# A change to a kernel

A Trainium2 kernel in Tile. Each change is traced through the code before it is run; then its result is given, and at the end why.

## The inputs

From the reference program:

~~~python
D_MODEL = 1024
BATCH = 1
SEQ = 512
DEPTH = 2
DEC_BATCH = 8
DEC_SEQ = 16
PAST_LEN = 256
CHUNK = 64
N_PREV_CHUNKS = 8
WINDOW = N_PREV_CHUNKS * CHUNK
BAND = (N_PREV_CHUNKS + 1) * CHUNK
N_HEADS = 8
HEAD_DIM = 64
ATTN_W = N_HEADS * HEAD_DIM
CONV_W = 512
CONV_K = 3
REL_CLIP = 128
N_REL = 2 * REL_CLIP + 1
D_FF = 2816
EPS = 1e-6
NEG_INF = -1e30
IN_COLS = 3 * CONV_W + 3 * ATTN_W + 2 * D_MODEL
kernel_name = "hybrid_shortconv_chunkband_macaron_step"
_drawn_inputs = setup_inputs
def setup_inputs(seed: int = 0) -> dict:
    key = jax.random.key(seed)
    ks = jax.random.split(key, 24)
    f32 = jnp.float32
    kv_rows = min(WINDOW, PAST_LEN)
    def nrm(k, shape, scale):
        return jax.random.normal(k, shape, f32) * scale
    def gain(k, shape):
        return 1.0 + 0.02 * jax.random.normal(k, shape, f32)
    return {
        "x_prompt": nrm(ks[0], (BATCH, SEQ, D_MODEL), 1.0),
        "x_sample": nrm(ks[1], (DEC_BATCH, DEC_SEQ, D_MODEL), 1.0),
        "cache_k": nrm(ks[2], (DEPTH, DEC_BATCH, kv_rows, N_HEADS, HEAD_DIM), 1.0),
        "cache_v": nrm(ks[3], (DEPTH, DEC_BATCH, kv_rows, N_HEADS, HEAD_DIM), 1.0),
        "state_conv": nrm(ks[4], (DEPTH, DEC_BATCH, CONV_K - 1, CONV_W), 1.0),
        "norm_ffn1": gain(ks[5], (DEPTH, D_MODEL)),
        "w_ffn1_gu": nrm(ks[6], (DEPTH, D_MODEL, 2 * D_FF), D_MODEL ** -0.5),
        "w_ffn1_down": nrm(ks[7], (DEPTH, D_FF, D_MODEL), D_FF ** -0.5),
        "norm_mix": gain(ks[8], (DEPTH, D_MODEL)),
        "w_in": nrm(ks[9], (DEPTH, D_MODEL, IN_COLS), D_MODEL ** -0.5),
        "b_gate": nrm(ks[10], (DEPTH, 2 * D_MODEL), 0.02),
        "w_conv": nrm(ks[11], (DEPTH, CONV_K, CONV_W), CONV_K ** -0.5),
        "rel_bias": nrm(ks[12], (DEPTH, N_HEADS, N_REL), 0.1),
        "w_conv_out": nrm(ks[13], (DEPTH, CONV_W, D_MODEL), CONV_W ** -0.5),
        "w_attn_out": nrm(ks[14], (DEPTH, ATTN_W, D_MODEL), ATTN_W ** -0.5),
        "w_o": nrm(ks[15], (DEPTH, D_MODEL, D_MODEL), D_MODEL ** -0.5),
        "norm_ffn2": gain(ks[16], (DEPTH, D_MODEL)),
        "w_ffn2_gu": nrm(ks[17], (DEPTH, D_MODEL, 2 * D_FF), D_MODEL ** -0.5),
        "w_ffn2_down": nrm(ks[18], (DEPTH, D_FF, D_MODEL), D_FF ** -0.5),
        "norm_final": gain(ks[19], (D_MODEL,)),
    }
def setup_inputs(seed=0):
    import zlib
    import numpy as np
    out = dict(_drawn_inputs(seed))
    spreads = {}
    factors = {'norm_ffn1': 3.304,
     'b_gate': 29.241,
     'rel_bias': 20.466,
     'norm_ffn2': 5.412,
     'norm_final': 8.049}
    for name, (base, spread) in spreads.items():
        noise = np.random.default_rng([zlib.crc32(name.encode()), seed]).standard_normal(out[name].shape)
        drawn = base * np.exp(spread * noise) if base else spread * noise
        out[name] = __import__('jax').numpy.asarray(drawn.astype(out[name].dtype))
    for name, factor in factors.items():
        out[name] = (out[name] * factor).astype(out[name].dtype)
    return out
~~~

## The kernel

This version passes the check below. Parts that the changes do not touch are left out, as marked.

~~~python
from contextlib import ExitStack
import numpy as np
import concourse.bass as bass
import concourse.tile as tile
from concourse import mybir
from concourse._compat import with_exitstack
from concourse.masks import make_identity
F32 = mybir.dt.float32
F32R = mybir.dt.float32r
AF = mybir.ActivationFunctionType
ALU = mybir.AluOpType
PSUM = bass.MemoryType.PSUM
P = 128
D = 1024
L = 2
SEQ = 512
NB = 8
TS = 16
T = SEQ + NB * TS
HT = T // 2
PAST = 256
H = 8
HD = 64
AW = H * HD
CW = 512
FF = 2816
KT = D // P
FT = FF // P
FH = FT // 2
CT = CW // P
CHUNK = 64
CLIP = 128
CH = 1024
EPS = 1e-6
NEG = -1e30
USEG = 2 + TS
NP = KT // 2
NT = T // P
FFNS = {"a0": ((4, 4, 4, 4, 4, 2), 4), "b0": ((2, 4, 4, 4, 8), 0),
        "a1": ((4, 4, 4, 4, 4, 2), 0), "b1": ((3, 4, 4, 4, 4, 3), 0)}
PARTS = slice(0, 3 * P), slice(3 * P, T)
TURNS = (
    ("r0d1", "g3e1", "g3e2", "g3e2", "g3e2"), ("g0e3", "g1e2", "g1e3", "g1e3", "g1e3"),
    ("g2e3", "g2e4", "g2e7", "g2e7", "g2e7"), ("g0e3", "g0e4", "g0e7", "g0e7", "g0e7"),
)
ROWS = (1, 2)
XT4, XN6, XT7, X21, X22, X11, XT5 = range(7)
UW = 2 + SEQ + NB * USEG
O_G1, O_GM, O_G2, O_GF = 0, L * KT, 2 * L * KT, 3 * L * KT
O_BG = O_GF + KT
O_WC = O_BG + L * 2 * KT
O_ST = O_WC + L * 3 * CT
NSM = O_ST + L * CT * NB * 2
def chunk_at(name, j):
    at = 0
    for n in FFNS[name][0]:
        if j < at + n:
            return at, n
        at += n
def by_seven(name, j):
    at, n = chunk_at(name, j)
    return n == 4 and at >= FFNS[name][1] and at + n < FT
def ffn_order(name):
    chunks, plain = FFNS[name]
    out, held, j0 = [], [], 0
    for n in chunks:
        ms = list(range(KT)) if held else []
        step = max(2, -(-KT // n))
        for j in range(j0, j0 + n):
            out.append(("std" if j < plain else "gu", j))
            if ms and by_seven(name, held[0]):
                for _ in range((ROWS if n > 2 else (1, 1)).count(j - j0)):
                    out.append(("rows", (ms[:4], held)))
                    ms = ms[4:]
            elif ms:
                out.append(("down", [(m, held) for m in ms[:step]]))
                ms = ms[step:]
        held = list(range(j0, j0 + n))
        j0 += n
    return out + [("cut", None)] + [("down", [(m, held)]) for m in range(KT)]
def mixer_order():
    mix = lambda *rows: ("mix", rows)
    out = [("v", None)] + [mix(("q", p), ("k", p)) for p in range(AW // P)]
    for c in range(0, CT, 2):
        out += [mix(("C", c + i), ("V", c + i)) for i in range(2)] + [mix(("B", c), ("B", c + 1))]
    gates = [mix(("g", m), ("g", m + 1)) for m in range(0, 2 * KT, 2)]
    out += gates[:2] + [("co", m) for m in range(4)]
    for i, g in enumerate(gates[2:]):
        name, m = ("co", 4 + 2 * i) if i < 2 else ("ao", 2 * i - 4)
        out += [g, (name, m), (name, m + 1)]
    return out + [("o", m) for m in range(KT)]
def kinds():
    out = []
    def plain(n):
        out.extend([8] * (n // 8) + [n % 8] * (n % 8 > 0))
    def ffn(name):
        held = 0
        for what, a in ffn_order(name):
            if what == "gu":
                plain(held)
                held = 0
                out.append("gu")
            elif what == "std":
                held += 2 * KT
            elif what == "cut":
                plain(held)
                held = 0
            elif what == "rows":
                plain(held)
                held = 0
                out.append("gu")
            else:
                held += sum(len(js) for _, js in a)
        plain(held)
    for l in range(L):
        ffn(f"a{l}")
        held = 0
        for what, _ in mixer_order():
            if what == "mix":
                plain(held)
                held = 0
                out.append("mix")
            else:
                held += {"v": KT * AW // P, "o": KT}.get(what, CT)
        plain(held)
        ffn(f"b{l}")
    return out
def two(ps):
    return ps[:, :, :HT]
def halves(t):
    return t.rearrange("p (a b) -> p a b", a=2)
@with_exitstack
def trunk(ctx: ExitStack, tc: tile.TileContext, xin, wst, small, pbias, samplebias, kcache, vcache,
          yout, ko, vo, co):
    nc = tc.nc
    PE, DVE, ACT, POOL, SP = nc.tensor, nc.vector, nc.scalar, nc.gpsimd, nc.sync
    cp = ctx.enter_context(tc.tile_pool(name="cp", bufs=1))
    xp = ctx.enter_context(tc.tile_pool(name="xp", bufs=1))
    hp = ctx.enter_context(tc.tile_pool(name="hp", bufs=KT))
    wp = ctx.enter_context(tc.tile_pool(name="wp", bufs=3))
    tp = ctx.enter_context(tc.tile_pool(name="tp", bufs=4))
    sp = ctx.enter_context(tc.tile_pool(name="sp", bufs=2))
    ps = ExitStack()
    banks = {}
    def layout(name, pairs):
        ps.close()
        banks.clear()
        for tag, n in (("acc", 2 * pairs), ("pr", 4 - 4 * pairs), ("att", 4)):
            if n:
                banks[tag] = ps.enter_context(
                    tc.tile_pool(name=f"{tag}{name}", bufs=n, space=PSUM, reuse_waits="tile"))
    ORDERED = {mybir.EngineType.PE, mybir.EngineType.DVE, mybir.EngineType.Activation}
    def acc(name):
        return banks["acc"].tile([P, 2, 512], F32, tag="acc", name=name)
    def att(name):
        return banks["att"].tile([P, 512], F32, tag="att", name=name)
    def pr(name):
        return banks["pr"].tile([P, 512], F32, tag="pr", name=name)
    def tmp(name):
        return tp.tile([P, UW], F32, tag="t", name=name)[:, :T]
    def split(hi, lo, src):
        ACT.copy(hi, src)
        DVE.tensor_tensor(out=lo, in0=src, in1=hi.bitcast(F32), op=ALU.subtract)
    slabs, n = [], 0
    for kind in kinds():
        if kind in ("gu", "mix"):
            slabs += [(kind, n, i) for i in range(4)]
            n += 2
        else:
            slabs.append(("plain", n, kind * P))
            n += 1
    assert n == wst.shape[0]
    raws, ready = [], []
    sums, pool, spool = {}, [None], [None]
    def load(i):
        while len(raws) <= i:
            n = len(raws)
            raw = wp.tile([P, CH], F32, tag="raw", name=f"raw{n}", bufs=3)
            raws.append(raw)
            SP.dma_start(raw, wst[n])
        return raws[i]
    def add(out, a, b):
        DVE.tensor_tensor(out=out, in0=a, in1=b, op=ALU.add)
    h1, h2 = slice(0, CH // 2), slice(CH // 2, CH)
    whole = slice(0, CH)
    sources = {}
    def source(i):
        if i >= len(slabs):
            return None
        if i not in sources:
            kind, n, arg = slabs[i]
            ra = load(n)
            if kind == "plain":
                sources[i] = [(ra, slice(0, arg))]
            elif arg == 0:
                sources[i] = [(ra, whole)]
            else:
                rb = load(n + 1)
                if arg == 1 and kind == "gu":
                    st = sums[n] = pool[0].tile([P, CH], F32, tag="s65", name=f"s65_{n}", bufs=1)
                    add(st[:, h2], rb[:, h1], rb[:, h2])
                    add(st[:, h1], st[:, h2], ra[:, h1])
                    sources[i] = [(st, whole)]
                elif arg == 1:
                    flush()
                    st = sums[n] = spool[0].tile([P, CH // 2], F32, tag="s6", name=f"s6_{n}", bufs=1)
                    add(ra[:, h1], ra[:, h1], rb[:, h1])
                    add(st, ra[:, h1], rb[:, h2])
                    add(rb[:, h1], rb[:, h1], rb[:, h2])
                    sources[i] = [(st, h1), (rb, h1)]
                elif arg == 2:
                    if kind == "gu":
                        add(ra[:, h1], ra[:, h1], rb[:, h1])
                    add(ra[:, h2], sums.pop(n)[:, h1], ra[:, h2])
                    sources[i] = [(ra, whole)]
                else:
                    sources[i] = [(rb, h2)]
        return sources[i]
    pending = []
    def prep(i):
        if i < len(ready) or i >= len(slabs):
            return
        assert i == len(ready)
        parts = source(i)
        hi = wp.tile([P, CH], F32R, tag="whi", name=f"whi{i}", bufs=3)
        lo = wp.tile([P, CH], F32R, tag="wlo", name=f"wlo{i}", bufs=3)
        ready.append((hi, lo))
        o = 0
        for src, c in parts:
            d = slice(o, o + c.stop - c.start)
            o = d.stop
            ACT.copy(hi[:, d], src[:, c])
            pending.append((lo[:, d], src[:, c], hi[:, d]))
    def flush():
        for lo, src, hi in pending:
            DVE.tensor_tensor(out=lo, in0=src, in1=hi.bitcast(F32), op=ALU.subtract)
        pending.clear()
    used = [0]
    def slab(hold=False):
        flush()
        i = used[0]
        used[0] += 1
        while len(ready) < min(i + 2, len(slabs)):
            prep(len(ready))
            flush()
        prep(i + 2)
        if not hold:
            flush()
        return ready[i], slabs[i]
    def ahead():
        source(len(ready))
    def begin():
        prep(used[0] + 2)
    def quiet():
        used[0] += 1
        return ready[used[0] - 1]
    def chunk():
        return slab()[0]
    hold = [False]
    class Tiles:
        def __init__(self):
            self.cur = None
            self.at = self.n = 0
        def take(self):
            if self.at == self.n:
                self.cur, (kind, _, width) = slab(hold[0])
                assert kind == "plain"
                self.at, self.n = 0, width // P
            j = self.at
            self.at += 1
            return tuple(c[:, j * P : (j + 1) * P] for c in self.cur)
    tiles = Tiles()
    def soon():
        return tc.high_priority(offset=300)
    def multiply(ps, ws, xs, first, last):
        (wh, wl), (xh, xl) = ws, xs
        for j, (w, x) in enumerate(((wh, xh), (wh, xl), (wl, xh))):
            for a in range(2):
                PE.matmul(ps[:, a, :HT], w, x[:, a * HT : (a + 1) * HT],
                          start=first and j == 0, stop=last and j == 2)
    def steps(ps, ops, at=()):
        n = len(ops)
        for k, (xh, xl) in enumerate(ops):
            if k in at:
                at[k]()
            multiply(ps, tiles.take(), (xh, xl), k == 0, k == n - 1)
            yield
    def product(ps, ops, at=()):
        for _ in steps(ps, ops, at):
            pass
    def block(ps, s, half, ops, ks, start, stop):
        for kp in ks:
            w = [z[:, (half * NP + kp) * P : (half * NP + kp + 1) * P] for z in s]
            xh, xl = ops(kp)
            for j, (a, b) in enumerate(((w[0], xh), (w[0], xl), (w[1], xh))):
                PE.matmul(ps, a, b, start=start and kp == 0 and j == 0,
                          stop=stop and kp == NP - 1 and j == 2, skip_group_check=True)
    sm = cp.tile([P, NSM], F32, name="sm")
    ACT.dma_start(sm, small)
    ident = cp.tile([P, P], F32, name="ident")
    make_identity(nc, ident)
    ones = cp.tile([P, P], F32, name="ones")
    POOL.memset(ones, 1.0)
    epst = cp.tile([P, 1], F32, name="epst")
    POOL.memset(epst, EPS)
    early = cp.tile([P, 1], F32, name="early")
    less = cp.tile([P, L * KT], F32, name="less")
    POOL.tensor_scalar(out=less, in0=sm[:, O_GM : O_GM + L * KT], scalar1=-1.0, scalar2=None, op0=ALU.mult)
    x = [xp.tile([P, T], F32, name=f"x{k}") for k in range(KT)]
    for k in range(KT):
        SP.dma_start(x[k], xin[:, k, :])
        if k == 0:
            raws.append(wp.tile([P, CH], F32, tag="raw", name="raw0", bufs=3))
# ... lines 314 to 316 left out
    def norm(name, goff, ssum):
        out = []
        for k in range(KT):
            g = sm[:, goff + k : goff + k + 1]
            hi = hp.tile([P, T], F32R, tag="hhi", name=f"hhi{name}_{k}")
            lo = hp.tile([P, T], F32R, tag="hlo", name=f"hlo{name}_{k}")
# ... lines 323 to 334 left out
        st.caps = sp.tile([P, T], F32, tag="rr", name=f"caps{name}", bufs=2)
        st.rr = sp.tile([P, T], F32, tag="rr", name=f"rr{name}", bufs=2)
        def sums():
            st.sums([ssum], st.bank)
            st.roots()
            st.turn(ssum, st.r)
        def spread():
            for a in range(2):
                c = slice(a * HT, (a + 1) * HT)
                ps = pr(f"nbc{name}_{a}")[:, :HT]
                PE.matmul(ps, ones, ssum[:, c], start=True, stop=True)
                ACT.copy(st.rr[:, c], ps)
        return out, st, (sums, spread)
    class Stats:
        def __init__(self, name):
            self.name = name
            self.s = sp.tile([P, NT], F32, tag="nrms", name=f"nrms{name}", bufs=3)
            self.r = sp.tile([P, NT], F32, tag="ninv", name=f"ninv{name}", bufs=2)
        def sums(self, parts, ps):
            self.ps = ps
            for c in range(NT):
                for i, z in enumerate(parts):
                    PE.matmul(ps[:, c : c + 1], z[:, c * P : (c + 1) * P], ones[:, 0:1],
                              start=i == 0, stop=i == len(parts) - 1)
        def roots(self):
            ACT.activation(self.s, self.ps[:, :NT], AF.Sqrt, bias=epst[:, 0:1], scale=1.0 / D)
            DVE.reciprocal(self.r, self.s)
        def turn(self, out, r):
            n = out.shape[1] // P
            DVE.tensor_tensor(out=out.rearrange("p (c t) -> p c t", c=n),
                              in0=ident.unsqueeze(1).to_broadcast([P, n, P]),
                              in1=r.unsqueeze(2).to_broadcast([P, n, P]), op=ALU.mult)
    def scaled(out, ps, rr):
        DVE.tensor_tensor(out=halves(out), in0=two(ps), in1=halves(rr), op=ALU.mult)
    class Expand(Stats):
        def __init__(self, fp, name, goff, prev):
            super().__init__(name)
            self.fp, self.goff, self.prev = fp, goff, prev
            self.ssum = fp.tile([P, T], F32, tag="ssum", name=f"ssum{name}", bufs=1)
            self.rho = fp.tile([P, T], F32, tag="rho", name=f"rho{name}", bufs=1)
            self.ops, self.late = [], []
            self.sq = self.rest = self.rr = None
            self.known = False
        def final(self, m, square=True):
            kp, odd = divmod(m, 2)
            n = f"{self.name}_{kp}"
            if not odd:
                self.E = self.fp.tile([P, 3, HT], F32, name=f"xe{n}", tag="even", bufs=1)
                hi = self.fp.tile([P, 7, HT], F32R, name=f"xhi{n}", tag=f"xhi{kp}")
                lo = self.fp.tile([P, 7, HT], F32R, name=f"xlo{n}", tag=f"xlo{kp}")
                self.ops.append((hi, lo))
            else:
                O = self.fp.tile([P, 5, HT], F32, name=f"xo{n}", tag="odd", bufs=1)
            E = self.E
# ... lines 389 to 393 left out
            B = O[:, 3:5] if odd else E[:, 0:3:2]
# ... lines 395 to 413 left out
                def rest():
                    ACT.copy(hi[:, 0:3], O[:, 0:3])
                    self.late.append((lo[:, 0:3], O[:, 0:3], hi[:, 0:3]))
                    if end:
                        self.flush()
# ... lines 419 to 425 left out
        def flush(self):
            for lo, src, hi in self.late:
                DVE.tensor_tensor(out=lo, in0=src, in1=hi.bitcast(F32), op=ALU.subtract)
            self.late.clear()
        def weights(self, m):
            if m == KT - 3:
                source(used[0] + 3)
            elif m == KT - 1:
                self.flush()
                ahead()
                flush()
                begin()
        def square(self, m):
            if m == 0:
                ACT.activation(self.ssum, x[0], AF.Square)
            else:
                self.sq = tmp(f"sq{self.name}_{m}")
                ACT.activation(self.sq, x[m], AF.Square)
        def add(self):
            if self.sq is not None:
                add(self.ssum, self.ssum, self.sq)
            self.sq = None
        def total(self, ps):
            self.sums([self.ssum], ps)
        def root(self):
            ACT.activation(self.s, self.ps[:, :NT], AF.Sqrt, bias=epst[:, 0:1], scale=1.0 / D)
        def diagonal(self):
            DVE.reciprocal(self.r, self.s)
            if self.prev is not None:
                DVE.tensor_tensor(out=self.r, in0=self.r, in1=self.prev.s, op=ALU.mult)
            self.turn(self.ssum, self.r)
        def spread(self, ps):
            for a in range(2):
                c = slice(a * HT, (a + 1) * HT)
                PE.matmul(ps[a], ones, self.ssum[:, c], start=True, stop=True)
            for a in range(2):
                ACT.copy(self.rho[:, a * HT : (a + 1) * HT], ps[a])
            ACT.activation(early, epst, AF.Silu)
            self.known = True
        def inverse(self):
            self.rr = sp.tile([P, T], F32, tag="rr", name=f"rr{self.name}", bufs=2)
            DVE.tensor_tensor(out=self.rr, in0=self.rho, in1=self.prev.rr, op=ALU.mult)
    def opening(fp, name, goff, n, put, tails):
# ... lines 469 to 471 left out
        whi, wlo = (wp.tile([P, CH], F32R, tag=f"w{t}", name=f"w{t}0", bufs=3) for t in ("hi", "lo"))
        ready.append((whi, wlo))
        for k in range(KT):
            g = sm[:, goff + k : goff + k + 1]
            hi = hp.tile([P, T], F32R, tag="hhi", name=f"hhi{name}_{k}")
            lo = hp.tile([P, T], F32R, tag="hlo", name=f"hlo{name}_{k}")
# ... lines 478 to 490 left out
        def out(i):
# ... lines 492 to 500 left out
            u = tmp(f"u{name}_{j}") if j > 1 else sp.tile([P, T], F32, tag="rr", name=f"u{name}_{j}", bufs=2)
# ... lines 502 to 507 left out
        def begun():
            ex.total(att(f"nps{name}"))
            ex.root()
            ex.diagonal()
        at = {2: {4: begun}, 3: {1: lambda: ex.spread([att(f"nbc{name}_{a}")[:, :HT] for a in range(2)])}}
# ... lines 513 to 542 left out
        def parts(j, u):
            hi = hp.tile([P, T], F32R, tag="hhi", name=f"ahi{name}_{j}")
            lo = hp.tile([P, T], F32R, tag="hlo", name=f"alo{name}_{j}")
            split(hi, lo, u)
            put(j, (hi, lo))
# ... lines 548 to 552 left out
        def new(i):
            return bank(f"m{i}{n}")[:, :HT]
        def mul(ps, s, half, x, start):
            for ks in (range(NP // 2), range(NP // 2, NP)):
                block(ps, s, half, x, ks, start, True)
                yield
        def weights():
            with tc.high_priority(offset=150):
                return chunk()
# ... lines 562 to 588 left out
    def gate_up(fp, n, ex, first, turned, tails, put, j, pair, later, at):
        pa, pb, pc = (att(f"p{i}{n}")[:, :HT] for i in "abc")
        def cap(name):
            return fp.tile([P, 2, HT], F32, tag="cap", name=f"{name}{n}", bufs=5)
        def mul(ps, s, half, x, ks, start, stop):
            block(ps, s, half, lambda kp: tuple(z[:, x] for z in ex.ops[kp]), ks, start, stop)
        def spot(name):
            step(later, f"g{at}{name}")
# ... lines 597 to 633 left out
            def third():
                mul(pc, s2, 1, X22, every, False, True)
                add(u[:, t2], pc, u2)
# ... lines 637 to 690 left out
        def tail(weights=True):
# ... lines 692 to 694 left out
            hi = hp.tile([P, T], F32R, tag="hhi", name=f"ahi{n}")
            lo = hp.tile([P, T], F32R, tag="hlo", name=f"alo{n}")
# ... lines 697 to 708 left out
    class Pair:
        def __init__(self, fp, name, i, later, spots):
            self.fp, self.name, self.i, self.later, self.spots = fp, name, i, later, spots
            self.E, self.X, self.done = None, {}, 0
        def product(self, n, u, g, hi, lo):
            if self.E is None:
                z = self.E = self.fp.tile([P, 3, HT], F32, name=f"de{n}", tag="even", bufs=1)
# ... lines 716 to 718 left out
            else:
                z = self.O = self.fp.tile([P, 5, HT], F32, name=f"do{n}", tag="odd", bufs=1)
# ... lines 721 to 728 left out
        def low(self, lo, hi, z):
            DVE.tensor_tensor(out=lo, in0=z, in1=hi.bitcast(F32), op=ALU.subtract)
        def keep(self, kinds, hi, lo):
            for i, kind in enumerate(kinds):
                c = slice(i * HT, (i + 1) * HT)
                self.X[kind] = hi[:, c], lo[:, c]
        def rest(self):
            E, O = self.E, self.O
# ... lines 737 to 741 left out
            hi, lo = (hp.tile([P, T], F32R, tag=f"h{i}", name=f"t{i}{self.name}") for i in ("hi", "lo"))
# ... lines 743 to 747 left out
            hi, lo = (self.fp.tile([P, HT], F32R, tag=f"t4{i}{self.i}", name=f"t4{i}{self.name}", bufs=1)
# ... lines 749 to 754 left out
    def step(later, place):
        for p in later:
            while p.done < 5 and p.spots[p.done] == place:
                next(p.work)
                p.done += 1
    def down_rows(fp, n, ms, pairs, tails, later):
        A, B = (acc(f"d{i}{n}") for i in "ab")
# ... lines 762 to 765 left out
        def mul(ps, s, half, kind, start):
            for u in range(2):
                for i, pair in enumerate(pairs):
                    kp = half * NP + 2 * u + i
                    wh, wl = (z[:, kp * P : (kp + 1) * P] for z in s)
                    xh, xl = pair.X[kind]
                    for j, (w, y) in enumerate(((wh, xh), (wh, xl), (wl, xh))):
                        PE.matmul(ps[u], w, y, start=start and i == 0 and j == 0,
                                  stop=i == 1 and j == 2, skip_group_check=True)
        def place(name):
            step(later, f"r{int(second)}{name}")
        def tail():
            for t in tails:
                t(False)
            tails.clear()
        def stage(name, ps, scale=0.5):
            z = fp.tile([P, 2, HT], F32, tag="cap", name=f"{name}{n}", bufs=5)
            if ps is A:
                ACT.activation(z, two(A), AF.Copy, scale=scale)
            else:
                for u in range(2):
                    ACT.activation(z[:, u], ps[u], AF.Copy, scale=scale)
            return z
        def send(z, r, cols):
            for u in range(2):
                POOL.dma_start(x[ms[2 * u + r]][:, cols], z[:, u], accum_op=ALU.add)
        def take(ps, r, cols, scale=0.5):
            for u in range(2):
                xs = x[ms[2 * u + r]][:, cols]
                DVE.scalar_tensor_tensor(out=xs, in0=ps[u], scalar=scale, in1=xs, op0=ALU.mult, op1=ALU.add)
# ... lines 796 to 832 left out
    def ffn(name, fp, ex, goff, after, end=False):
        act, tails, later, pairs = {}, [], [], {}
        first_two = FFNS[name][0][-1] == 4
        nxt = None
        chunks, plain = FFNS[name]
        last = FT - chunks[-1]
        hold[0] = True
        mode = ExitStack()
        free = min(j for j in range(FT) if by_seven(name, j)) + 2
        def order(engines):
            mode.close()
            mode.enter_context(tc.manual_schedule(engines=engines))
# ... lines 845 to 908 left out
    def mixer(l, after):
        with tc.tile_pool(name=f"yp{l}", bufs=1, reuse_waits="tile") as yp, \
             tc.tile_pool(name=f"op{l}", bufs=1, reuse_waits="tile") as op:
            yas = yp.tile([P, CT, T], F32, name=f"ya{l}")
            h, st, stats = norm(f"m{l}", O_GM + l * KT, yas[:, 0, :])
            rr = st.rr
            ycp = [yp.tile([P, 2, T], F32, name=f"yc{l}_{c}") for c in range(CT // 2)]
# ... lines 916 to 919 left out
            cs = st.caps[:, t1], st.caps[:, t2], op.tile([P, HT], F32, name=f"c5{l}")
            gates = {}
            def sigmoid(g, m, scale=1.0):
                bg = O_BG + l * 2 * KT + m
                ACT.activation(g, g, AF.Sigmoid, bias=sm[:, bg : bg + 1], scale=scale)
            layout(f"a{l}", 0)
            with tc.tile_pool(name=f"mp{l}", bufs=2, reuse_waits="tile") as mp:
                cn = mp.tile([P, CT, 2 * (1 + NB)], F32, name=f"cn{l}", bufs=1)
                rr2 = mp.tile([P, T], F32, name=f"rr2{l}", bufs=1)
                def pair(n, *given):
                    return seven(f"{l}_{n}", pr, ops.X, *cs, *given)
                def upper(u):
                    return lambda pb: add(u[:, t1], pb, cs[0]), lambda pc: add(u[:, t2], pc, cs[1])
                def lower(g, scale=-1.0):
                    def by(c, src):
                        DVE.scalar_tensor_tensor(out=g[:, c], in0=src, scalar=scale, in1=rr[:, c],
                                                 op0=ALU.mult, op1=ALU.mult)
                    def second(pa):
                        add(g[:, t2], pa, cs[2])
                        by(t2, g[:, t2])
                    return second, lambda pa: by(t1, pa)
                def both(n, u, g, third, last, scale=-1.0):
                    (up1, up2), (lo2, lo1) = upper(u), lower(g, scale)
                    def end1(pc):
                        up2(pc)
                        third()
                    def end2(pa):
                        lo1(pa)
                        last()
                    return pair(n, up1, lo2, end1, end2)
                def gate_pair(m):
                    u, g = gates[m], gates[m + 1] = tmp(f"g{l}_{m}"), tmp(f"g{l}_{m + 1}")
                    def third():
                        DVE.tensor_tensor(out=u, in0=u, in1=rr, op=ALU.mult)
                        sigmoid(u, m)
                    return both(f"g{m}", u, g, third, lambda: sigmoid(g, m + 1))
# ... lines 956 to 961 left out
                        def third():
                            DVE.tensor_tensor(out=u, in0=u, in1=rr, op=ALU.mult)
                            DVE.tensor_tensor(out=ycs[c], in0=ycs[c], in1=u, op=ALU.mult)
                        def last():
                            DVE.tensor_tensor(out=ycs[c + 1], in0=ycs[c + 1], in1=g, op=ALU.mult)
# ... lines 967 to 972 left out
            with tc.tile_pool(name=f"gp{l}", bufs=1, reuse_waits="tile") as gp, \
# ... lines 974 to 988 left out
    class Operands:
        def __init__(self, l, pool, h, first, second):
            self.l, self.h = l, h
            self.ts = [tuple(pool.tile([P, 3, HT], F32R, name=f"t{i}{l}_{kp}") for i in ("hi", "lo"))
                       for kp in range(NP)]
            self.a = [halves(z) for z in first]
            self.b = [halves(second[kp % len(second)]) for kp in range(NP)]
            t1, t2 = slice(0, HT), slice(HT, T)
            of_h = lambda odd, c: lambda kp: tuple(z[:, c] for z in h[2 * kp + odd])
            made = lambda i: lambda kp: tuple(z[:, i] for z in self.ts[kp])
            self.X = {"11": of_h(0, t1), "T5": of_h(0, t2), "21": of_h(1, t1), "22": of_h(1, t2),
                      "N6": made(0), "T7": made(1), "T4": made(2)}
        def gains(self, kp):
            e, o = (O_GM + self.l * KT + k for k in (2 * kp, 2 * kp + 1))
            return sm[:, e : e + 1], sm[:, o : o + 1], less[:, o - O_GM : o - O_GM + 1]
        def minus(self, out, a, s, b):
            DVE.scalar_tensor_tensor(out=out, in0=a, scalar=s, in1=b, op0=ALU.mult, op1=ALU.subtract)
        def parts(self, hi, lo, z):
            ACT.copy(hi, z)
            DVE.tensor_tensor(out=lo, in0=z, in1=hi.bitcast(F32), op=ALU.subtract)
        def early(self, kp):
            a, b = self.a[kp], self.b[kp]
            ge, _, no = self.gains(kp)
            ACT.activation(b[:, 1], x[2 * kp][:, HT:], AF.Copy, scale=ge)
            self.minus(a[:, 1], x[2 * kp][:, :HT], ge, b[:, 1])
            self.minus(a[:, 0], x[2 * kp + 1][:, HT:], no, a[:, 1])
            self.parts(*(z[:, 0] for z in self.ts[kp]), a[:, 0])
        def late(self, kp):
            a, b = self.a[kp], self.b[kp]
            _, go, no = self.gains(kp)
            self.minus(b[:, 0], x[2 * kp + 1][:, HT:], go, b[:, 1])
            self.minus(b[:, 1], x[2 * kp + 1][:, :HT], no, a[:, 0])
            self.parts(*(z[:, 1:3] for z in self.ts[kp]), b)
        def t5(self, kp):
            self.parts(*(z[:, HT:] for z in self.h[2 * kp]), self.a[kp][:, 1])
    def outputs(l, gp, X, st, cs, ycs, yas, sigmoid, gates):
        rr, t1, t2 = st.rr, slice(0, HT), slice(HT, T)
        spare = [gp.tile([P, 2, T], F32, name=f"mm{l}_{i}") for i in range(2)]
# ... lines 1027 to 1064 left out
        def parts(pool, tag, name, src):
            hi, lo = (pool.tile([P, T], F32R, tag=f"{tag}{i}", name=f"{name}{i}") for i in ("hi", "lo"))
            split(hi, lo, src)
            return hi, lo
        def out(m, y, then=None):
            py = acc(f"py{l}_{m}")
            product(py, y)
            if then:
                then()
            g = gates[m]
            if m < KT:
                DVE.tensor_tensor(out=halves(mm[m]), in0=two(py), in1=halves(g), op=ALU.mult)
            else:
                DVE.tensor_tensor(out=halves(g), in0=two(py), in1=halves(g), op=ALU.mult)
                add(mm[m - KT], mm[m - KT], g)
            flush()
        yc, ya, mo = [], [], []
        def take(y, name, srcs):
            for c, src in enumerate(srcs):
                y.append(parts(gp, f"y{c}", f"{name}{l}_{c}", src))
        def give(ms):
            for m in ms:
                mo.append(parts(hp, "h", f"m{l}_{m}", mm[m]))
# ... lines 1088 to 1098 left out
    def attention(l, h, norms, stats, ops, mp, yas, ycp, both, others):
# ... lines 1100 to 1102 left out
        NQ = SEQ // P
        KS = PAST + TS
        bd = mp.tile([P, NB, npair, 2 * TS], F32, name=f"bd{l}", bufs=1)
        POOL.memset(bd, 0.0)
        ks = mp.tile([P, npair, NB * TS], F32, name=f"ks{l}", bufs=1)
        qa, ka = {}, {}
        def qk(p):
            q = qa[p] = mp.tile([P, T], F32, name=f"q{l}_{p}", tag="q")
            k = ka[p] = mp.tile([P, T], F32, name=f"k{l}_{p}", tag="k")
            def queries():
                DVE.scalar_tensor_tensor(out=q, in0=q, scalar=HD ** -0.5, in1=rr, op0=ALU.mult, op1=ALU.mult)
                for e in range(2):
                    r = slice(e * HD, (e + 1) * HD)
                    POOL.tensor_copy(bd[r, :, p, e * TS : (e + 1) * TS],
                                     q[r, SEQ:].rearrange("p (b t) -> p b t", b=NB))
            def keys():
                POOL.dma_start(ko[l, :, p, :], k)
                POOL.tensor_copy(ks[:, p, :], k[:, SEQ:])
            return both(f"qk{p}", q, k, queries, keys)
        def work():
            for p in range(1, npair):
                yield from qk(p)
            yield from others
        def fill(n):
            for _ in range(n):
                next(stream, None)
# ... lines 1129 to 1143 left out
        vs = [mp.tile([P, AW], F32, name=f"v{l}_{t}", bufs=1) for t in range(nt)]
# ... lines 1145 to 1158 left out
        def scores(p):
            heads = [2 * p + e for e in range(2)]
            bias, ss, st = [], [], []
            for hh in heads:
                n = f"{l}_{hh}"
                bias.append(mp.tile([P, SEQ], F32, name=f"bias{n}", tag="bias"))
                POOL.dma_start(bias[-1], pbias[l, hh])
                POOL.memset(bias[-1][0:CHUNK, SEQ - CHUNK :], NEG)
                ss.append(mp.tile([P, offs[-1] + SEQ], F32, name=f"s{n}", tag="s") if p % 2
                          else ycp[hh % 2].rearrange("p a t -> p (a t)"))
                st.append(mp.tile([P, 4, NQ], F32, name=f"st{n}", tag="st", bufs=4))
# ... lines 1170 to 1190 left out
        def weigh(hh, s, st):
            parts = [(offs[i], (i + 1) * P) for i in range(NQ)]
            softmax(s, st, parts)
            for i, (o, w) in enumerate(parts):
                ACT.activation(s[:, o : o + w], s[:, o : o + w], AF.Copy, scale=st[:, 3, i : i + 1])
            weights[hh] = s
        def values(p):
            pt = [mp.tile([P, offs[-1] + SEQ], F32, name=f"pt{l}_{2 * p + e}", tag="pt") for e in range(2)]
            at = [sum(P * (NQ - i) for i in range(j)) for j in range(NQ)]
            def turn(j, e):
                w = (NQ - j) * P
                s = weights[2 * p + e]
                ptp = att(f"ptp{l}_{2 * p + e}_{j}")[:, :w]
                for i in range(j, NQ):
                    PE.transpose(ptp[:, (i - j) * P : (i - j + 1) * P],
                                 s[:, offs[i] + j * P : offs[i] + (j + 1) * P], ident)
                with soon():
                    (ACT.copy if e else DVE.tensor_copy)(pt[e][:, at[j] : at[j] + w], ptp)
# ... lines 1209 to 1235 left out
        sbias = mp.tile([P, KS], F32, name=f"sbias{l}", bufs=1)
        POOL.dma_start(sbias, samplebias[l])
        G = 4
        held, ptx = {}, [None]
        def sscores(b):
            n = f"{l}_{b}"
            kcs = []
            for e, tag in enumerate("qk"):
                kc = mp.tile([P, T], F32, name=f"kc{n}_{e}", tag=tag)
                kcs.append(kc[:, : npair // 2 * KS].rearrange("p (a k) -> p a k", k=KS))
                SP.dma_start(kcs[e][:, :, :PAST], kcache[l, b, :, e * npair // 2 : (e + 1) * npair // 2])
            vraw = mp.tile([P, offs[-1] + SEQ], F32, name=f"vc{n}", tag="s")
# ... lines 1248 to 1250 left out
            vn = mp.tile([P, SEQ], F32, name=f"vn{n}", tag="bias")[:TS, :AW]
# ... lines 1252 to 1258 left out
            box = mp.tile([P, offs[-1] + SEQ], F32, name=f"ss{n}", tag="pt")
            s = box[:, :KS]
            st = mp.tile([P, 4, NQ], F32, name=f"sst{n}", tag="st", bufs=4)
# ... lines 1262 to 1312 left out
    def softmax(s, st, parts):
        n = len(parts)
        with soon():
            DVE.tensor_scalar(out=st[:, 1, :n], in0=st[:, 0, :n], scalar1=-1.0, scalar2=None, op0=ALU.mult)
        for i, (o, w) in enumerate(parts):
            ACT.activation(s[:, o : o + w], s[:, o : o + w], AF.Exp, bias=st[:, 1, i : i + 1],
                           accum_out=st[:, 2, i : i + 1])
        with soon():
            DVE.reciprocal(st[:, 3, :n], st[:, 2, :n])
    def conv(l, c, pair, upper, c5, rr2, cn, y):
# ... lines 1323 to 1325 left out
        u = tp.tile([P, UW], F32, name=f"u{n}", tag="t")
# ... lines 1327 to 1329 left out
        def minus(out, a, b):
            DVE.scalar_tensor_tensor(out=out, in0=a, scalar=-1.0, in1=b, op0=ALU.mult, op1=ALU.mult)
        def third(pc):
            half(pc)
            DVE.tensor_tensor(out=ct, in0=ct, in1=rr2, op=ALU.mult)
            minus(u[:, 2 + HT : 2 + SEQ], y[:, HT:SEQ], ct[:, HT:SEQ])
            minus(us[:, :, 2:], samp(y), samp(ct))
# ... lines 1337 to 1351 left out
    class Final:
        def __init__(self):
            self.st = Stats("f")
            self.ssum = [pool[0].tile([P, c.stop - c.start], F32, tag=t, name=f"fsum{a}", bufs=1)
                         for a, (c, t) in enumerate(zip(PARTS, ("ssum", "rho")))]
        def all(self, ops):
            ws = [[tiles.take() for _ in ops] for m in range(KT)]
            flush()
            rr = sp.tile([P, PARTS[0].stop], F32, tag="rr", name="frr", bufs=2)
            A, B = PARTS
# ... lines 1362 to 1396 left out
        def product(self, a, m, ops, ws):
            n = PARTS[a].stop - PARTS[a].start
            self.pd = att(f"pdf{a}_{m}")[:, :n]
            for k, ((xh, xl), (wh, wl)) in enumerate(zip(ops, ws)):
                for j, (w, z) in enumerate(((wh, xh), (wh, xl), (wl, xh))):
                    PE.matmul(self.pd, w, z[:, PARTS[a]], start=k == 0 and j == 0,
                              stop=k == len(ops) - 1 and j == 2)
        def take(self, a, m, added):
            xm = x[m][:, PARTS[a]]
            DVE.scalar_tensor_tensor(out=xm, in0=self.pd, scalar=0.5, in1=xm, op0=ALU.mult, op1=ALU.add)
            self.sq = self.ssum[a] if m == 0 else tmp(f"sqf{a}_{m}")[:, : xm.shape[1]]
            ACT.activation(self.sq, xm, AF.Square)
            if m and added:
                add(self.ssum[a], self.ssum[a], self.sq)
        def add(self, z, start=False, stop=False):
            for b in range(2):
                PE.matmul(self.ps[:, b : b + 1], z[:, b * P : (b + 1) * P], ones[:, 0:1],
                          start=start, stop=stop)
        def root(self, a):
            cs = slice(PARTS[a].start // P, PARTS[a].stop // P)
            ACT.activation(self.st.s[:, cs], self.ps, AF.Sqrt,
                           bias=epst[:, 0:1], scale=1.0 / D)
        def turn(self, a):
            cs = slice(PARTS[a].start // P, PARTS[a].stop // P)
            DVE.reciprocal(self.st.r[:, cs], self.st.s[:, cs])
            self.st.turn(self.ssum[a], self.st.r[:, cs])
        def spread(self, a):
            ps = att(f"nbcf{a}")[:, : PARTS[a].stop - PARTS[a].start]
            PE.matmul(ps, ones, self.ssum[a], start=True, stop=True)
            return ps
        def out(self, k, c, rr):
            DVE.scalar_tensor_tensor(out=x[k][:, c], in0=x[k][:, c], scalar=sm[:, O_GF + k : O_GF + k + 1],
                                     in1=rr, op0=ALU.mult, op1=ALU.mult)
            (ACT if c == PARTS[1] and k % 2 else SP).dma_start(yout[:, k, c], x[k][:, c])
    fp = ExitStack()
    def open_pool(name):
        pool[0] = fp.enter_context(tc.tile_pool(name=name, bufs=1, reuse_waits="tile"))
# ... lines 1434 to 1440 left out
        def after(st):
            open_pool(f"fp{l}")
            return Expand(pool[0], f"b{l}", O_G2 + l * KT, st)
# ... lines 1444 to 1451 left out
def _cols(w):
    k, m = w.shape
    return w.reshape(k // P, P, m // P, P).transpose(2, 0, 1, 3)
def _stream(i):
    def chunks(tiles):
        if not tiles:
            return np.zeros((0, P, CH), np.float32)
        t = np.concatenate([z.reshape(-1, P, P) for z in tiles])
        t = np.concatenate([t, np.zeros((-len(t) % 8, P, P), t.dtype)])
        return t.reshape(-1, 8, P, P).transpose(0, 2, 1, 3).reshape(-1, P, CH)
# ... lines 1462 to 1493 left out
        held = []
# ... lines 1495 to 1510 left out
    def cols(a):
        return a.reshape(-1, P).T
# ... lines 1513 to 1524 left out
_OUTS = {
# ... lines 1526 to 1530 left out
def kernel(**inputs):
# ... lines 1532 to 1535 left out
    for name, a in _layout(inputs).items():
        a = np.ascontiguousarray(a)
        arrays[f"in_{name}"] = a
        args.append(nc.dram_tensor(f"in_{name}", a.shape, mybir.dt.from_np(a.dtype), kind="ExternalInput").ap())
    for name, shape in _OUTS.items():
        args.append(nc.dram_tensor(f"out_{name}", shape, F32, kind="ExternalOutput").ap())
# ... lines 1542 to 1561 left out
~~~

## The check

Each version is built for the chip and then run in the instruction-level simulator with its race detector on. The run must end, and the outputs must be finite and agree with the reference within bounds. A version can fail by a data race, a semaphore race, a deadlock, NaN or inf, wrong values, a read of memory that it has not written, or a refusal by the build. The simulator fills memory that was never written with NaN and refuses most reads of bytes that still belong to an earlier tile. Tile gives a tile its slot at its first write; tiles of one tag take their slots in the order in which the code first writes them, while other ready work may be reordered; a deadlock over slots is found when the kernel is built.

## Change 1, to the kernel above

~~~diff
--- before.py
+++ after.py
@@ -37,7 +37,7 @@
 NP = KT // 2
 NT = T // P
 FFNS = {"a0": ((4, 4, 4, 4, 4, 2), 4), "b0": ((2, 4, 4, 4, 8), 0),
-        "a1": ((4, 4, 4, 4, 4, 2), 0), "b1": ((3, 4, 4, 4, 4, 3), 0)}
+        "a1": ((2, 4, 4, 4, 4, 4), 0), "b1": ((2, 4, 4, 4, 4, 4), 0)}
 PARTS = slice(0, 3 * P), slice(3 * P, T)
 TURNS = (
     ("r0d1", "g3e1", "g3e2", "g3e2", "g3e2"), ("g0e3", "g1e2", "g1e3", "g1e3", "g1e3"),
~~~

### Trace

1. The diff has one hunk, in `FFNS`. Entry `a1` goes from `(4, 4, 4, 4, 4, 2)` to `(2, 4, 4, 4, 4, 4)`, and `b1` from `(3, 4, 4, 4, 4, 3)` to the same new tuple; both keep plain 0. Indirectly touched are `ffn_order`, `kinds`, the length of `wst`, `by_seven`, `free`, `first_two`, `last`, the down operands in `hp` tags `hhi`/`hlo`, and the weight tags `raw`, `whi`, `wlo` (3 slots each).

2. Coverage. Is every one of the 22 columns still made? 2+4·5 = 22 = `FT`. Chunk starts are 0, 2, 6, 10, 14, 18. `by_seven` holds for 2, 6, 10 and 14 (14+4 = 18 < 22) and fails for 18 (22 < 22 is false) and for 0 (n is 2). So `free` is 2+2 = 4, the value `b0` has.

3. Order, first trips: j=0,1 give `gu` only. In chunk 2..5, `held` is [0,1] and step is max(2, 2) = 2, so four trips send 8 downs of 2 tiles. Middle, chunk 6..9: `held` is [2..5] by seven, and `ROWS` gives `rows` at offsets 1 and 2 with `ms[:4]` each, which consumes all 8. Last, chunk 18..21: `held` is [14..17], again rows at offsets 1 and 2. Then `cut`, and 8 downs with `held` [18..21], 4 tiles each. No down is lost.

4. Does `assert n == wst.shape[0]` trip? `kinds` walks `ffn_order`; `_layout` and `_stream` are partly left out. How the host walks the order cannot be read here, so nothing is concluded about it.

5. Which branches change? `first_two = FFNS[name][0][-1] == 4` was false for all four entries (ends 2, 8, 2, 3) and is now true for `a1` and `b1`. Its use is in the left-out body of `ffn`, so its effect stays open.

6. Operand slots: the last chunk holds 4 `hhi`/`hlo` pairs and `hp` has `bufs=KT` = 8. Four fit beside the four of the previous chunk as a count; the pair tiles `t{i}` share these tags, and their placement is in left-out lines. No fault is shown here.

7. The end of the kernel. `Final.all(self, ops)` opens with `ws = [[tiles.take() for _ in ops] for m in range(KT)]`. Before the change the last chunk of `b1` has 3 columns: 8·3 = 24 tiles. The `cut` starts a fresh slab, and a slab is 8 tiles, so that is 3 slabs, equal to `bufs=3` of `whi` and `wlo`. Now 8·4 = 32 tiles, which `plain` makes 4 slabs of 8.

8. Can four slabs be held at once? Call them S0..S3. `Tiles.take` calls `slab`, whose `prep(i + 2)` writes `whi`/`wlo` for the slab two ahead. S2 is prepared by the end of S0's take. S1's take prepares S3: `hi = wp.tile(... tag="whi" ... bufs=3)`, then `ACT.copy(hi[:, d], src[:, c])`. S3 is the fourth tile in the ring, so it needs S0's slot. S0 is read by the products of m=0 and m=1 (4 tiles each), which `product(self, a, m, ops, ws)` issues only after the whole comprehension.

9. Does some order resolve that? The S3 copy needs S0 released by all its readers. `product` runs per part `a` over `PARTS`, so S0 is read for a=0 and for a=1. If part 0 goes through all m first, its m=6 and m=7 need S3, while S0 still has its a=1 readers for m=0,1 queued behind them on PE. That is a cycle: S3 waits for S0, S0 waits for part 1, part 1 waits for part 0's m=6.

10. Does PE escape by running ahead? The `att` pool has 4 banks, and each `pdf{a}_{m}` is freed by `take` on DVE. The explicit `flush()` after `ws` puts S3's `lo` subtraction before those takes, and that subtraction needs S3's `hi`. If DVE keeps that order, PE stops after four products, m=0..3 of part 0; part 1 is never reached. The lines 1362 to 1396 that give the loop are left out. Interleaving the parts per m would put S0's four readers within four banks and escape. The separate `ssum[a]`, `root(a)` and `spread(a)` suit parts taken in turn.

11. Could it instead be a stale read? Tile releases a slot only after all accessors of the tile, so the S0 reads traced later hold the slot. The result is a wait, not an overwrite.

12. Weighing. The intermediate chunks walk cleanly; `first_two` and the host layout stay unseen. The strongest fault is at the tail of `b1`: four weight slabs held through a three-slot ring, with their readers placed after the fourth write. The forecast is a deadlock over the `whi`/`wlo` slots, found when the kernel is built.

Verdict before the run: it deadlocks (chance of passing: 9 in 100).

### Result

The version deadlocked.

~~~text
DeadlockException: Deadlock detected!
Tile whi681_26811 (needed by I-26813, InstTensorCopy from kernel.py::232) is waiting for a slot of tag 'whi' of pool 'wp' (bufs=3); all of that tag's slots are held by whi678_26739, whi679_26772, whi680_26795.
Tile pdf0_4_26882 (needed by I-26883, InstMatmult from kernel.py::1402) is waiting for a slot of tag 'att' of pool 'attg1' (bufs=4); all of that tag's slots are held by pdf0_0_26816, pdf0_1_26831, pdf0_2_26848, pdf0_3_26865.
If the tiles on a line above must be live at the same time, raise bufs= for their tag or give some of them another tag.
  line 1542, in kernel: with tile.TileContext(nc) as tc:
~~~

## Trying a fix

Steps 7 to 10 found it: whi678, whi679 and whi680 fill the 3 slots, whi681 is S3, and pdf0_4 waits behind the held banks. The last slab needs storage outside that ring; the finished gate operands' tags xhi0 and xlo0 offer it without enlarging wp.

~~~diff
--- before.py
+++ after.py
@@ -223,6 +223,10 @@
         assert i == len(ready)
         parts = source(i)
-        hi = wp.tile([P, CH], F32R, tag="whi", name=f"whi{i}", bufs=3)
-        lo = wp.tile([P, CH], F32R, tag="wlo", name=f"wlo{i}", bufs=3)
+        if i == len(slabs) - 1:
+            hi = pool[0].tile([P, CH], F32R, tag="xhi0", name=f"whi{i}")
+            lo = pool[0].tile([P, CH], F32R, tag="xlo0", name=f"wlo{i}")
+        else:
+            hi = wp.tile([P, CH], F32R, tag="whi", name=f"whi{i}", bufs=3)
+            lo = wp.tile([P, CH], F32R, tag="wlo", name=f"wlo{i}", bufs=3)
         ready.append((hi, lo))
         o = 0
~~~

S3 now waits only for the gate operands of `b1`, whose matmuls precede the tail, so no later reader of S0 is needed. The slab takes 4096 bytes in each 8960-byte slot, so no space should be added. The risk is a left-out tail line that still uses those operands, or an effect of `first_two` or of four final operands that the deadlock hid. Passing looks more likely than not. Chance of passing: 77 in 100.

The patched version passed the check.

The run confirms that one slab outside the ring ends the wait; the patched version was not run on a chip. The patch cures the fault and keeps both new tuples. It gives up room to prepare that slab before the last readers of `xhi0` and `xlo0` finish. Raising `bufs` of `whi` and `wlo` to 4 is another place, untested for space. The forecast guessed at left-out tail lines, as it said.

## Why change 1 failed

The deciding rule comes from the message: tiles of one tag that must live together cannot outnumber its slots. `Final.all` takes every down-weight tile of the last `b1` chunk before any product reads one. The first slab is read again for part 1, and that comes after `pdf0_4`, which waits for a bank behind the fourth slab's `lo` subtraction on DVE. In this order all slabs of that chunk must be held together. Before the change, the ending of 3 columns protected these lines, because its three slabs just filled the ring.

On a chip. The build stops while the instructions are being ordered, so no program exists and nothing reaches a chip.

The trace in hindsight. Step 8 decided it, and steps 9 and 10 predicted both halves of the message. Recounted, 8·3 = 24 and 8·4 = 32 tiles hold, as do the chunk starts and `free` = 4. One detail of step 10 is false: the explicit `flush()` after `ws` does not place S3's `lo` subtraction, because `slab` begins with `flush()` and the take of S2 has already emptied `pending`. The subtraction still comes before the takes on DVE, so the conclusion stands.

Step 10 rested partly on the left-out loop of `all`; the four held `pdf0` tiles settle that the first products run through part 0 alone. The build got past `assert n == wst.shape[0]`, which settles the count in step 4. What `first_two` selects stays unseen, but the patched version keeps both entries ending in 4 and passes, so the branch does no harm that the check finds. The same run settles step 6: the operand slots suffice.

To carry over. When a change lengthens the last chunk whose weights are all taken before the first product, count chunk columns times `KT`, divide by 8 tiles per slab, rounding up, and compare with the `bufs` of `whi` and `wlo`. A larger count deadlocks where the last reader of the slab whose slot is wanted comes after work that waits for the new slab; readers that can finish without that slab free the slot.
